# A change to a kernel

A Trainium2 kernel in Tile. Each change is traced through the code before it is run; then its result is given, and at the end why.

## The inputs

From the reference program:

~~~python
D_MODEL = 1024
BATCH = 1
SEQ = 2048
DEPTH = 1
DEC_BATCH = 8
DEC_SEQ = 16
PAST_LEN = 2048
CHUNK = 64
HEAD_DIM = 64
ATTN_WIDTH = D_MODEL // 2
N_Q_HEADS = ATTN_WIDTH // HEAD_DIM
N_KV_HEADS = 2
GROUP = N_Q_HEADS // N_KV_HEADS
KV_WIDTH = N_KV_HEADS * HEAD_DIM
WINDOW = 128
WINDOW_CHUNKS = WINDOW // CHUNK
CONV_CH = D_MODEL - ATTN_WIDTH
CONV_KERNEL = 31
D_FF = 4 * D_MODEL
PLE_DIM = 256
EPS = 1e-6
SPLITS = [ATTN_WIDTH, ATTN_WIDTH + KV_WIDTH, ATTN_WIDTH + 2 * KV_WIDTH, ATTN_WIDTH + 2 * KV_WIDTH + CONV_CH]
IN_WIDTH = ATTN_WIDTH + 2 * KV_WIDTH + 2 * CONV_CH
kernel_name = "hymba_swa_sink_conformer_stream_step"
_drawn_inputs = setup_inputs
def setup_inputs(seed: int = 0) -> dict:
    key = jax.random.key(seed)
    ks = jax.random.split(key, 32)
    f32 = jnp.float32
    def nrm(k, shape, scale):
        return jax.random.normal(k, shape, f32) * scale
    def gain(k, shape):
        return 1.0 + 0.05 * jax.random.normal(k, shape, f32)
    cache_rows = min(WINDOW, PAST_LEN)
    return {
        'x_prompt': nrm(ks[0], (BATCH, SEQ, D_MODEL), 1.0),
        'x_sample': nrm(ks[1], (DEC_BATCH, DEC_SEQ, D_MODEL), 1.0),
        'p_prompt': nrm(ks[2], (DEPTH, BATCH, SEQ, PLE_DIM), 1.0),
        'p_sample': nrm(ks[3], (DEPTH, DEC_BATCH, DEC_SEQ, PLE_DIM), 1.0),
        'cache_k': nrm(ks[4], (DEPTH, DEC_BATCH, cache_rows, N_KV_HEADS, HEAD_DIM), 1.0),
        'cache_v': nrm(ks[5], (DEPTH, DEC_BATCH, cache_rows, N_KV_HEADS, HEAD_DIM), 1.0),
        'state_conv': nrm(ks[6], (DEPTH, DEC_BATCH, CONV_KERNEL - 1, CONV_CH), 0.5),
        'norm_mix': gain(ks[7], (DEPTH, D_MODEL)),
        'w_in': nrm(ks[8], (DEPTH, D_MODEL, IN_WIDTH), D_MODEL ** -0.5),
        'sinks': nrm(ks[9], (DEPTH, N_Q_HEADS), 0.5),
        'conv_w': nrm(ks[10], (DEPTH, CONV_KERNEL, CONV_CH), CONV_KERNEL ** -0.5),
        'conv_b': nrm(ks[11], (DEPTH, CONV_CH), 0.02),
        'ln_g': gain(ks[12], (DEPTH, CONV_CH)),
        'ln_b': nrm(ks[13], (DEPTH, CONV_CH), 0.02),
        'attn_out_g': gain(ks[14], (DEPTH, ATTN_WIDTH)),
        'conv_out_g': gain(ks[15], (DEPTH, CONV_CH)),
        'w_out': nrm(ks[16], (DEPTH, D_MODEL, D_MODEL), D_MODEL ** -0.5),
        'norm_ffn': gain(ks[17], (DEPTH, D_MODEL)),
        'w_up': nrm(ks[18], (DEPTH, D_MODEL, D_FF), D_MODEL ** -0.5),
        'w_down': nrm(ks[19], (DEPTH, D_FF, D_MODEL), D_FF ** -0.5),
        'norm_ple': gain(ks[20], (DEPTH, D_MODEL)),
        'w_ple_gate': nrm(ks[21], (DEPTH, D_MODEL, D_MODEL), D_MODEL ** -0.5),
        'w_ple': nrm(ks[22], (DEPTH, PLE_DIM, D_MODEL), PLE_DIM ** -0.5),
        'final_norm': gain(ks[23], (D_MODEL,)),
    }
def setup_inputs(seed=0):
    import zlib
    import numpy as np
    out = dict(_drawn_inputs(seed))
    spreads = {}
    factors = {'sinks': 8.0, 'ln_b': 5.602, 'norm_ple': 26.329}
    for name, (base, spread) in spreads.items():
        noise = np.random.default_rng([zlib.crc32(name.encode()), seed]).standard_normal(out[name].shape)
        drawn = base * np.exp(spread * noise) if base else spread * noise
        out[name] = __import__('jax').numpy.asarray(drawn.astype(out[name].dtype))
    for name, factor in factors.items():
        out[name] = (out[name] * factor).astype(out[name].dtype)
    return out
~~~

## The kernel

This version passes the check below.

~~~python
from contextlib import ExitStack, contextmanager
import concourse.bass as bass
import concourse.tile as tile
from concourse import mybir
from concourse.bass_utils import run_bass_kernel_spmd
from concourse.masks import make_identity
F32 = mybir.dt.float32
F32R = mybir.dt.float32r
AF = mybir.ActivationFunctionType
ALU = mybir.AluOpType
AX = mybir.AxisListType
PSUM = bass.MemoryType.PSUM
DRAM = bass.MemoryType.DRAM
P = 128
D = 1024
KD = D // P
SEQ = 2048
NPT = SEQ // P
NT = NPT + 1
DB = 8
DS = 16
CC = 512
KC = 31
HALO = KC - 1
DFF = 4096
NFF = DFF // P
PLE = 256
EPS = 1e-6
ALN = 512
CH = 64
NCHUNK = SEQ // CH
CACHE = 128
SCALE = 0.125
A_BLOCKS = [[0, 1, 2], [3, 4, 5], [6, 7, 8], [9, 10, 11], [12, 13, 14], [15, 16]]
CONV_A = [([0], (3,)), ([1, 2, 3, 4], (2, 3)), ([5, 6, 7, 8], (3,))]
CONV_LATE = [([9, 10, 11, 12], (3,)), ([13, 14, 15, 16], (3,))]
A_STEPS = {1: 4, 2: 4, 3: 3, 4: 3}
B_STEPS = (2, 1)
LATE_C = 1
BEHIND = 300
B_BLOCKS = [[0, 1, 2]] + [[1 + 2 * i, 2 + 2 * i] for i in range(1, NPT // 2)]
F_BLOCKS = [[1, 2, 3, 4], [5, 6, 7, 8], [9, 10, 11, 12], [13, 14, 15], [16, 0]]
FB = 4
GRP = 4
NW, RAW, XNB = 8, 3, 4
UPB = 3
EARLY = 7
PRE, PREO = 3000, 600
NRM, NRM2 = "avaa", "vavp"
TAILC, TAILP = 26, 28
@contextmanager
def later(tc, by):
    tc.cur_priority += by
    yield
    tc.cur_priority -= by
def hymba_layer(tc, a):
    nc = tc.nc
    ctx = ExitStack()
    with ctx:
        build(ctx, tc, nc, a)
def build(ctx, tc, nc, a):
    def col(t):
        return t * P
    def y_rows(t):
        if t == 0:
            return a["y_sample"]
        return a["y_prompt"][(t - 1) * P:t * P, :]
    dram = ctx.enter_context(tc.tile_pool(name="dram", bufs=1, space=DRAM))
    H = dram.tile([P, KD, 2, NT * P], F32, name="H")
    M = [dram.tile([P, 8, P], F32, name=f"M{t}") for t in range(NT)]
    X1 = [dram.tile([P, D], F32, name=f"X1_{t}") for t in range(NT)]
    X2 = [dram.tile([P, D], F32, name=f"X2_{t}") for t in range(NT)]
    const = ctx.enter_context(tc.tile_pool(name="const", bufs=1))
    ident = const.tile([P, P], F32, name="ident")
    make_identity(nc, ident)
    mhalf = const.tile([P, 2], F32, name="mhalf")
    nc.vector.memset(mhalf, -0.5)
    ones = const.tile([P, 2], F32, name="ones")
    nc.vector.memset(ones, 1.0)
    def rstd(out, ss, inv, w=1):
        e = nc.gpsimd
        e.tensor_scalar(out, ss, inv, EPS, ALU.mult, ALU.add)
        e.tensor_tensor(out, out, mhalf[:, 0:w], ALU.pow)
    rs1 = const.tile([P, NT], F32, name="rs1")
    vec = const.tile([P, 173], F32, name="vec")
    g_mix, g_b = vec[:, 0:8], vec[:, 8:12]
    g_attn, g_conv, g_ffn, g_ple = vec[:, 20:24], vec[:, 24:28], vec[:, 28:36], vec[:, 36:44]
    sinkp, sinks = vec[:, 44:48], vec[:, 48:49]
    cw = vec[:, 49:173].rearrange("p (j c) -> p j c", c=4)
    lnr = const.tile([P, 2, CC], F32, name="lnr")
    ors = const.tile([P, NT, 2], F32, name="ors")
    nsink = const.tile([P, 5], F32, name="nsink")
    nsinkp, nsinks = nsink[:, 0:4], nsink[:, 4:5]
    def pool(stack, name, bufs=2, side="left", space=None):
        kw = dict(space=space) if space is not None else dict(side=side)
        return stack.enter_context(tc.tile_pool(name=name, bufs=bufs, reuse_waits="tile", **kw))
    def split(hi, lo, src, eng=None):
        nc.scalar.copy(hi, src)
        (eng or nc.gpsimd).tensor_tensor(lo, src, hi.bitcast(F32), ALU.subtract)
    wpool = pool(ctx, "wpool", NW)
    def weight(src, scale=None, lo_eng=None):
        raw = wpool.tile([P, D], F32, name="raw", bufs=RAW, align_bytes=ALN)
        nc.sync.dma_start(raw, src)
        w = wpool.tile([P, 2, D], F32R, name="w", align_bytes=ALN)
        if scale is None:
            split(w[:, 0], w[:, 1], raw, lo_eng)
        else:
            nc.scalar.activation(w[:, 0], raw, AF.Copy, scale=scale)
            nc.vector.scalar_tensor_tensor(w[:, 1], raw, scale, w[:, 0].bitcast(F32), ALU.mult, ALU.subtract)
        return w
    cpool = pool(ctx, "cpool")
    psc = pool(ctx, "psc", 1, space=PSUM)
    mix = ExitStack()
    upool = pool(mix, "upool", 1)
    U = [(upool if i < 2 else cpool).tile([P, 4, HALO + 512], F32, name=f"U{i}", bufs=1) for i in range(4)]
    US = upool.tile([P, 4, DB, HALO + DS], F32, name="US", bufs=1)
    nc.gpsimd.memset(U[0][:, :, 0:HALO], 0.0)
    def conv_post(accs, off, t):
        tp = psc.tile([P, CC], F32, name="c")
        for cb in range(4):
            nc.tensor.transpose(tp[:, cb * P:(cb + 1) * P], accs[cb][:, off:off + P], ident)
        st = cpool.tile([P, 6], F32, name="st")
        mv = cpool.tile([P, 2], F32, name="mv")
        nc.vector.bn_stats(st, tp)
        nc.vector.bn_aggr(mv, st)
        rs = cpool.tile([P, 1], F32, name="lrs")
        rstd(rs, mv[:, 1:2], 1.0)
        nc.vector.scalar_tensor_tensor(tp, tp, mv[:, 0:1], lnr[:, 0], ALU.subtract, ALU.mult)
        z = cpool.tile([P, CC], F32, name="z", bufs=1)
        nc.vector.scalar_tensor_tensor(z, tp, rs, lnr[:, 1], ALU.mult, ALU.add)
        nc.scalar.activation(tp, z, AF.Tanh)
        nc.vector.scalar_tensor_tensor(z, tp, 1.0, z, ALU.add, ALU.mult)
        ss = cpool.tile([P, 1], F32, name="lss")
        nc.scalar.activation(tp, z, AF.Square, accum_out=ss)
        rstd(ors[:, t, 1:2], ss, 1.0 / CC)
        zt = psc.tile([P, CC], F32, name="c")
        for cb in range(4):
            nc.tensor.transpose(zt[:, cb * P:(cb + 1) * P], z[:, cb * P:(cb + 1) * P], ident)
        zc = cpool.tile([P, 4, P], F32, name="zc", tag="z", bufs=1)
        nc.scalar.copy(zc.rearrange("p k n -> p (k n)"), zt)
        nc.sync.dma_start(M[t][:, 4:8, :], zc)
    def conv_steps(tiles, pcb):
        n = len(tiles) * P
        c0 = (tiles[0] - 1) * P
        def shape(x):
            return x[:, 0:n].rearrange("p (b s) -> p b s", b=DB) if tiles[0] == 0 else x[:, 0:n]
        tall = [cpool.tile([P, 512], F32, name="acc", bufs=4) for _ in range(4)]
        accs = [shape(x) for x in tall]
        def view(cb, j):
            if tiles[0] == 0:
                return US[:, cb, :, j:j + DS]
            return U[c0 // 512][:, cb, c0 % 512 + j:c0 % 512 + j + n]
        own = [(cb, j) for cb in range(4) if cb not in pcb for j in range(KC)]
        per = len(own) // KC
        for j in range(KC):
            for cb in pcb:
                w_, acc = cw[:, j, cb:cb + 1], accs[cb]
                if j == 0:
                    nc.gpsimd.tensor_scalar(acc, view(cb, j), w_, g_b[:, cb:cb + 1], ALU.mult, ALU.add)
                else:
                    t = shape(cpool.tile([P, 512], F32, name="tap", align_bytes=ALN))
                    nc.scalar.activation(t, view(cb, j), AF.Copy, scale=w_)
                    nc.gpsimd.tensor_tensor(acc, acc, t, ALU.add)
            for cb, i in own[j * per:(j + 1) * per]:
                w_ = cw[:, i, cb:cb + 1]
                if i == 0:
                    pacc = shape(psc.tile([P, CC], F32, name="c"))
                    nc.vector.tensor_scalar(pacc, view(cb, i), w_, g_b[:, cb:cb + 1], ALU.mult, ALU.add)
                else:
                    nc.vector.scalar_tensor_tensor(accs[cb] if i == KC - 1 else pacc, view(cb, i), w_, pacc,
                                                   ALU.mult, ALU.add)
            yield
        for i, t in enumerate(tiles):
            conv_post(tall, i * P, t)
            yield
    def steps(gen, k, *after):
        with ExitStack() as st:
            st.enter_context(later(tc, BEHIND))
            for i in after:
                st.enter_context(tc.issue_after(i.ins))
            for _ in range(k):
                next(gen, None)
    conv_a = (x for block in CONV_A for x in conv_steps(*block))
    conv_l = (x for block in CONV_LATE for x in conv_steps(*block))
    pa = ExitStack()
    apool = pool(pa, "apool", side="right")
    psa = pool(pa, "psa", space=PSUM)
    xt_q = {}
    def load_x(t):
        xt = apool.tile([P, D], F32, name="xt", bufs=3)
        nc.sync.dma_start(xt, a["x"][t])
        xt_q[t] = xt
    w_ag = [None] * 8
    def load_w_in(i, lo_eng=None):
        return weight(a["w_in"][i].rearrange("p k n -> p (k n)"), 0.5 if 6 <= i < 10 else None, lo_eng)
    def norm_tile(t, first):
        xt = xt_q.pop(t)
        xn = apool.tile([P, D], F32, name="xn", bufs=3)
        ss = apool.tile([P, 1], F32, name="ss", bufs=4)
        nc.scalar.activation(xn, xt, AF.Square, accum_out=ss)
        rs = apool.tile([P, 1], F32, name="rs", bufs=4)
        rstd(rs, ss, 1.0 / D)
        if first:
            nc.vector.tensor_scalar(xn, xt, rs, None, ALU.mult)
        else:
            nc.scalar.activation(xn, xt, AF.Copy, scale=rs)
        return xn
    def transpose_split(dst, xns, gain, ps, tag, bufs):
        n = len(xns) * P
        for k in range(KD):
            tp = ps.tile([P, 512], F32, name=tag, bufs=bufs)
            for i, xn in enumerate(xns):
                nc.tensor.transpose(tp[:, i * P:(i + 1) * P], xn[:, k * P:(k + 1) * P], ident)
            d = dst(k)
            nc.scalar.activation(d[:, 0, 0:n], tp[:, 0:n], AF.Copy, scale=gain[:, k:k + 1])
            nc.vector.scalar_tensor_tensor(d[:, 1, 0:n], tp[:, 0:n], gain[:, k:k + 1],
                                           d[:, 0, 0:n].bitcast(F32), ALU.mult, ALU.subtract)
    def proj(ps, w, act, n):
        i = 0
        for k in range(KD):
            m = act(k)
            for wp, ap_ in ((0, 0), (0, 1), (1, 0)):
                nc.tensor.matmul(ps, w(wp, k), m[:, ap_, 0:n], start=(i == 0), stop=(i == 3 * KD - 1))
                i += 1
    for t in A_BLOCKS[0]:
        load_x(t)
    nc.sync.dma_start(vec, a["vec"])
    xns0 = [norm_tile(t, True) for t in A_BLOCKS[0]]
    w_ag[0] = load_w_in(6)
    w_ag[4] = load_w_in(10, nc.vector)
    nc.sync.dma_start(lnr, a["lnr"].partition_broadcast(P))
    nc.gpsimd.tensor_scalar(lnr, lnr, 0.5, None, ALU.mult)
    nc.vector.tensor_scalar(nsink, vec[:, 44:49], -1.0, None, ALU.mult)
    for bi, tiles in enumerate(A_BLOCKS):
        n = len(tiles) * P
        for t in tiles if bi else ():
            load_x(t)
        xns = [norm_tile(t, False) for t in tiles] if bi else xns0
        hns = [apool.tile([P, 2, 2, 384], F32R, name="hn", bufs=7, align_bytes=ALN) for _ in range(KD // 2)]
        transpose_split(lambda k: hns[k // 2][:, k % 2], xns, g_mix, psa, "tr", 3)
        for k in range(0, KD, 2):
            nc.sync.dma_start(H[:, k:k + 2, :, col(tiles[0]):col(tiles[0]) + n],
                              hns[k // 2][:, :, :, 0:n].bitcast(F32))
        if bi == 0:
            for i in (1, 5, 2, 6, 3, 7):
                w_ag[i] = load_w_in(6 + i)
            usr = apool.tile([P, D], F32, name="xt", bufs=3)[:, 0:960].rearrange("p (c b r) -> p c b r", c=4, b=DB)
            nc.sync.dma_start(usr, a["state_t"])
            for cb in range(4):
                nc.scalar.copy(US[:, cb, :, 0:HALO], usr[:, cb])
        for cb in range(4):
            pa_ = psa.tile([P, 512], F32, name="mm", bufs=4)
            proj(pa_[:, 0:n], lambda wp, k: w_ag[cb][:, wp, k * P:(k + 1) * P], lambda k: hns[k // 2][:, k % 2], n)
            pg_ = psa.tile([P, 512], F32, name="mm", bufs=4)
            proj(pg_[:, 0:n], lambda wp, k: w_ag[4 + cb][:, wp, k * P:(k + 1) * P], lambda k: hns[k // 2][:, k % 2], n)
            th = apool.tile([P, 384], F32, name="tg", bufs=2)
            ta = nc.scalar.activation(th[:, 0:n], pg_[:, 0:n], AF.Tanh, scale=0.5)
            o = 0
            if tiles[0] == 0:
                glu = nc.vector.scalar_tensor_tensor(
                    US[:, cb, :, HALO:HALO + DS], th[:, 0:P].rearrange("p (b s) -> p b s", b=DB), 1.0,
                    pa_[:, 0:P].rearrange("p (b s) -> p b s", b=DB), ALU.add, ALU.mult)
                o = P
            while o < n:
                c0 = col(tiles[0]) + o - P
                w = min(n - o, 512 - c0 % 512)
                ub, c0 = U[c0 // 512], HALO + c0 % 512
                glu = nc.vector.scalar_tensor_tensor(ub[:, cb, c0:c0 + w], th[:, o:o + w], 1.0, pa_[:, o:o + w],
                                               ALU.add, ALU.mult)
                o += w
            steps(conv_a, A_STEPS.get(bi, 0), glu, ta)
        for t in tiles:
            if t in (4, 8, 12):
                nc.gpsimd.tensor_copy(U[t // 4][:, :, 0:HALO], U[t // 4 - 1][:, :, 512:512 + HALO])
    pa.close()
    pb = ExitStack()
    psmp = ExitStack()
    spool = pool(psmp, "spool", 1, side="right")
    kn = spool.tile([P, DB, DS], F32, name="kn")
    qb = spool.tile([P, DB, 2, 4, DS], F32, name="qb")
    vtn = spool.tile([P, P], F32, name="vtn")
    bpool = pool(pb, "bpool", side="right")
    psb = pool(pb, "psb", space=PSUM)
    def load_h(tiles):
        hns = []
        for k in range(KD):
            h = bpool.tile([P, 2, 384], F32R, name="hnb", bufs=8, align_bytes=ALN)
            n = len(tiles) * P
            ld = nc.sync.dma_start(h[:, :, 0:n].bitcast(F32), H[:, k, :, col(tiles[0]):col(tiles[0]) + n])
            hns.append(h)
        return hns, ld
    wq = {}
    with later(tc, -PRE):
        hns0 = load_h(B_BLOCKS[0])
        for i in (4, 5, 0, 1, 2, 3):
            wq[i] = load_w_in(i, nc.vector if i in (4, 0, 2) else None)
    VA = {}
    def softmax(pl, sps, nk, npair, negs, sk):
        mx = pl.tile([P, 4], F32, name="mx")
        g = npair // len(sps)
        for i, s in enumerate(sps):
            nc.vector.tensor_reduce(mx[:, i * g:(i + 1) * g], s, AX.X, ALU.max)
        nm = pl.tile([P, 4], F32, name="nm")
        nc.vector.scalar_tensor_tensor(nm[:, 0:npair], mx[:, 0:npair], -SCALE, negs, ALU.mult, ALU.min)
        pr_ = pl.tile([P, 4, 192], F32, name="pr")
        den = pl.tile([P, 4], F32, name="den")
        for i in range(npair):
            nc.scalar.activation(pr_[:, i, 0:nk], sps[i // g][:, i % g, :], AF.Exp,
                                 bias=nm[:, i:i + 1], scale=SCALE, accum_out=den[:, i:i + 1])
        es = pl.tile([P, 4], F32, name="es")
        nc.vector.tensor_tensor(es[:, 0:npair], nm[:, 0:npair], sk, ALU.add)
        ex = nc.scalar.activation(es[:, 0:npair], es[:, 0:npair], AF.Exp)
        nc.vector.tensor_tensor(den[:, 0:npair], den[:, 0:npair], es[:, 0:npair], ALU.add)
        rc = pl.tile([P, 4], F32, name="rc")
        return pr_, rc, (nc.vector.reciprocal(rc[:, 0:npair], den[:, 0:npair]), ex)
    def chunk_attention(c, qt, qi, kt, mta, moff):
        npv = min(c, 2) * CH
        nk = npv + CH
        k0 = P + qi * CH - npv
        sps = []
        for kv in range(2):
            s = psb.tile([P, 512], F32, name="s")
            sv = s[:, 0:384].rearrange("p (g n) -> p g n", g=2)
            for p in range(2):
                nc.tensor.matmul(sv[:, p, 0:nk],
                                 qt[kv * 64:(kv + 1) * 64, qi, 2 * p:2 * p + 2].rearrange("p j q -> p (j q)"),
                                 kt[kv * 64:(kv + 1) * 64, k0:k0 + nk], start=True, stop=True)
            sps.append(sv[:, :, 0:nk])
        pr_, rc, last = softmax(bpool, sps, nk, 4, nsinkp, sinkp)
        for i in range(4):
            pv, ri = pr_[:, i, 0:nk], rc[:, i:i + 1]
            e_ = (NRM2 if c >= TAILC else NRM)[i]
            if e_ == 'a':
                nc.scalar.activation(pv, pv, AF.Copy, scale=ri)
            else:
                (nc.gpsimd if e_ == 'p' else nc.vector).tensor_scalar(pv, pv, ri, None, ALU.mult)
        pts = []
        if npv:
            t1 = psb.tile([P, 512], F32, name="pt")
            for i in range(4):
                nc.tensor.transpose(t1[0:npv, i * P:(i + 1) * P], pr_[:, i, 0:npv], ident)
            p1 = bpool.tile([P, 4, P], F32, name="p1")
            nc.scalar.copy(p1[0:npv], t1[0:npv, :].rearrange("p (i r) -> p i r", i=4))
            pts.append((p1, VA[c - npv // CH], npv))
        t2 = psb.tile([P, 512], F32, name="pt")
        for i in range(4):
            nc.tensor.transpose(t2[0:CH, i * P:(i + 1) * P], pr_[:, i, npv:nk], ident)
        p2 = bpool.tile([P, 4, P], F32, name="p2")
        (nc.vector.tensor_copy if c >= TAILP else nc.scalar.copy)(p2[0:CH], t2[0:CH, :].rearrange("p (i r) -> p i r", i=4))
        pts.append((p2, VA[c], CH))
        o = psb.tile([P, 512], F32, name="o", bufs=1)
        for j, (pp, va, n) in enumerate(pts):
            for kv in range(2):
                nc.tensor.matmul(o[kv * 64:(kv + 1) * 64, kv * 256:(kv + 1) * 256], va[0:n, kv * 64:(kv + 1) * 64],
                                 pp[0:n, 2 * kv:2 * kv + 2].rearrange("k i r -> k (i r)"),
                                 start=(j == 0), stop=(j == len(pts) - 1))
        for kv in range(2):
            hv = slice(kv * 64, (kv + 1) * 64)
            nc.scalar.copy(mta[hv, :, moff:moff + CH],
                           o[hv, kv * 256:(kv + 1) * 256].rearrange("p (j q) -> p j q", j=4))
        return last
    mts = spool.tile([P, 4, P], F32, name="mts")
    def sample_batch(b):
        vc = bpool.tile([P, P], F32, name="vc")
        nc.sync.dma_start(vc, a["cache_vt"][:, b])
        ks = bpool.tile([P, CACHE + DS], F32, name="ks")
        nc.sync.dma_start(ks[:, 0:CACHE], a["cache_kt"][:, b])
        nc.scalar.copy(ks[:, CACHE:CACHE + DS], kn[:, b])
        tp = psb.tile([P, 512], F32, name="pt")
        nc.tensor.transpose(tp[0:DS, 0:P], vtn[:, b * DS:(b + 1) * DS], ident)
        vn = bpool.tile([P, P], F32, name="vn")
        nc.scalar.copy(vn[0:DS], tp[0:DS, 0:P])
        s = psb.tile([P, 512], F32, name="s")
        nc.tensor.matmul(s[:, 0:CACHE + DS], qb[:, b].rearrange("p v j s -> p (v j s)"), ks, start=True, stop=True)
        pr_, rc, _ = softmax(bpool, [s[:, 0:CACHE + DS].rearrange("p (g n) -> p g n", g=1)], CACHE + DS, 1,
                          nsinks, sinks)
        tp = psb.tile([P, 512], F32, name="pt")
        nc.tensor.transpose(tp[:, 0:P], pr_[:, 0, 0:CACHE], ident)
        nc.tensor.transpose(tp[0:DS, P:2 * P], pr_[:, 0, CACHE:CACHE + DS], ident)
        p1 = bpool.tile([P, 4, P], F32, name="p1")
        nc.scalar.copy(p1[:, 0, :], tp[:, 0:P])
        nc.scalar.copy(p1[0:DS, 1, :], tp[0:DS, P:2 * P])
        o = psb.tile([P, 512], F32, name="o", bufs=1)
        nc.tensor.matmul(o[:, 0:P], p1[:, 0, :], vc, start=True, stop=False)
        nc.tensor.matmul(o[:, 0:P], p1[0:DS, 1, :], vn[0:DS], start=False, stop=True)
        on = bpool.tile([P, P], F32, name="on")
        nc.vector.tensor_scalar(on, o[:, 0:P], rc[:, 0:1], None, ALU.mult)
        ot = psb.tile([P, 512], F32, name="pt")
        nc.tensor.transpose(ot[:, 0:P], on, ident)
        for kv in range(2):
            nc.scalar.copy(
                mts[kv * 64:(kv + 1) * 64, :, b * DS:(b + 1) * DS],
                ot[kv * 64:(kv + 1) * 64, kv * 64:(kv + 1) * 64].rearrange("p (j s) -> p j s", j=4))
    def attn_stat(t, mta):
        sq = psb.tile([P, 512], F32, name="pt").rearrange("p (j n) -> p j n", j=4)
        nc.scalar.activation(sq, mta, AF.Square)
        sr = bpool.tile([P, P], F32, name="sra", bufs=1)
        nc.vector.tensor_reduce(sr, sq.rearrange("p j n -> p n j"), AX.X, ALU.add)
        st = psb.tile([P, 512], F32, name="pt")
        nc.tensor.matmul(st[:, 0:1], sr, ones[:, 0:1], start=True, stop=True)
        nc.vector.tensor_scalar(ors[:, t, 0:1], st[:, 0:1], 1.0 / CC, EPS, ALU.mult, ALU.add)
        nc.gpsimd.tensor_tensor(ors[:, t, 0:1], ors[:, t, 0:1], mhalf[:, 0:1], ALU.pow)
    nc.gpsimd.memset(qb, 0.0)
    for bi, tiles in enumerate(B_BLOCKS):
        n = len(tiles) * P
        hns, ld = load_h(tiles) if bi else hns0
        o = P if tiles[0] == 0 else 0
        pos = col(tiles[0]) + o - P
        qt = bpool.tile([P, 4, 4, CH], F32, name="qt")
        kt_n = bpool.tile([P, P + 256], F32, name="kt")
        vt_n = bpool.tile([P, CH + 256], F32, name="vt")
        if pos:
            nc.scalar.copy(kt_n[:, 0:P], kt[:, 256:256 + P])
            nc.scalar.copy(vt_n[:, 0:CH], vt[:, 256:256 + CH])
        kt, vt = kt_n, vt_n
        for i in (4, 5, 0, 1, 2, 3):
            ps = psb.tile([P, 512], F32, name="mm")
            proj(ps[:, 0:n], lambda wp, k: wq[i][:, wp, k * P:(k + 1) * P], lambda k: hns[k], n)
            src = ps[:, o:n]
            if i < 4:
                dst = qt[:, :, i, :]
                src = src.rearrange("p (c q) -> p c q", q=CH)
            elif i == 4:
                dst = kt[:, P:P + 256]
            else:
                dst = vt[:, CH:CH + 256]
            nc.scalar.copy(dst, src)
            if o:
                src = ps[:, 0:P].rearrange("p (b s) -> p b s", b=DB)
                if i == 4:
                    nc.vector.tensor_copy(kn, src)
                elif i == 5:
                    nc.vector.tensor_copy(vtn, ps[:, 0:P])
                else:
                    for kv in range(2):
                        hf_ = slice(kv * 64, (kv + 1) * 64)
                        nc.vector.tensor_copy(qb[hf_, :, kv, i, :], src[hf_])
        if o:
            nc.sync.dma_start(a["new_k_sample"].rearrange("p (b s) -> p b s", b=DB), kn)
            nc.sync.dma_start(a["new_v_sample"], vtn)
        n -= o
        c0 = pos // CH
        nch = n // CH
        for c in range(max(c0 - 1, 0), c0 + nch):
            w = P if c < c0 + nch - 1 else CH
            tp = psb.tile([P, 512], F32, name="pt")
            nc.tensor.transpose(tp[0:w, 0:P], vt[:, CH + (c - c0) * CH:CH + (c - c0) * CH + w], ident)
            va = bpool.tile([P, P], F32, name="va", bufs=5)
            nc.scalar.copy(va[0:w, :], tp[0:w, 0:P])
            VA[c] = va
        if bi == len(B_BLOCKS) - 1:
            nc.sync.dma_start(a["new_v_prompt"], vt[:, CH + P:CH + 256])
            nc.sync.dma_start(a["new_k_prompt"], kt[:, 256:256 + P])
        if bi == 3:
            nc.sync.dma_start(a["new_conv_sample"], US[:, :, :, DS:DS + HALO])
            nc.sync.dma_start(a["new_conv_prompt"], U[3][:, :, 512:512 + HALO])
        for i in range(nch):
            if i % 2 == 0:
                mta = bpool.tile([P, 4, P], F32, name="mta")
            late = chunk_attention(c0 + i, qt, i, kt, mta, i % 2 * CH)
            steps(conv_a, B_STEPS[i % 2], *late)
            if i == 1:
                sample_batch(bi)
            if i % 2:
                nc.sync.dma_start(M[1 + (c0 + i) // 2][:, 0:4, :], mta)
                attn_stat(1 + (c0 + i) // 2, mta)
    nc.sync.dma_start(M[0][:, 0:4, :], mts)
    attn_stat(0, mts)
    wo = [None] * KD
    def load_wo():
        for k in range(KD):
            g = g_attn[:, k:k + 1] if k < 4 else g_conv[:, k - 4:k - 3]
            wo[k] = weight(a["w_out"][k * P:(k + 1) * P, :], g)
    with later(tc, -PREO), tc.issue_after(ld.ins):
        load_wo()
    def residual(t, nh, xt, acc, h, ss):
        xs = xt[:, nh * 512:(nh + 1) * 512]
        nc.vector.scalar_tensor_tensor(xs, acc, ors[:, t, h:h + 1], xs, ALU.mult, ALU.add)
        if h:
            nc.scalar.activation(acc, xs, AF.Square, accum_out=ss[:, nh:nh + 1])
    def c_end(t, xt, ss):
        nc.sync.dma_start(X1[t], xt)
        nc.gpsimd.tensor_tensor(ss[:, 0:1], ss[:, 0:1], ss[:, 1:2], ALU.add)
        rstd(rs1[:, t:t + 1], ss[:, 0:1], 1.0 / D)
    def c_tile(t, ps_, mt, xt, ms, acct):
        nc.sync.dma_start(mt, M[t])
        nc.sync.dma_start(xt, a["x"][t])
        for i, m in enumerate(ms):
            split(m[:, 0], m[:, 1], mt[:, 2 * i:2 * i + 2])
        ss = cpool.tile([P, 2], F32, name="oss")
        for nh in range(2):
            for h in range(2):
                ps = ps_.tile([P, 512], F32, name="acc", **acct)
                i = 0
                for k in range(4 * h, 4 * h + 4):
                    for ap_, wp in ((0, 0), (0, 1), (1, 0)):
                        nc.tensor.matmul(ps, ms[k // 2][:, ap_, k % 2, :], wo[k][:, wp, nh * 512:(nh + 1) * 512],
                                         start=(i == 0), stop=(i == 11))
                        i += 1
                residual(t, nh, xt, ps, h, ss)
        c_end(t, xt, ss)
    C_EARLY = F_BLOCKS[0] + F_BLOCKS[1] + [0]
    for i, t in enumerate(C_EARLY[:EARLY]):
        if i % 2 == 0:
            xe = upool.tile([P, 2, D], F32, name="xe", tag=f"U{i // 2 % 2}", bufs=1)
        c_tile(t, psb, upool.tile([P, 8, P], F32, name="mte", tag="US", bufs=1), xe[:, i % 2],
               [bpool.tile([P, 2, 2, P], F32R, name="mse", tag="hnb", bufs=8, align_bytes=ALN) for _ in range(4)],
               dict(tag="mm"))
    pb.close()
    mix.close()
    pfl = ExitStack()
    hpool = pool(pfl, "hpool", 1)
    pc = ExitStack()
    opool = pool(pc, "opool", side="right")
    ps2 = pool(pc, "ps2", space=PSUM)
    hfs = {}
    def mlp_front(bi, ps, tag, bufs):
        tiles = F_BLOCKS[bi]
        hf = hpool.tile([P, KD, 2, FB * P], F32R, name="hf", align_bytes=ALN)
        hfs[bi] = hf
        xns = []
        for t in tiles:
            xn = hpool.tile([P, D], F32, name="xnf", bufs=XNB)
            nc.sync.dma_start(xn, X1[t])
            nc.vector.tensor_scalar(xn, xn, rs1[:, t:t + 1], None, ALU.mult)
            xns.append(xn)
        transpose_split(lambda k: hf[:, k, :, 0:len(tiles) * P], xns, g_ffn, ps, tag, bufs)
    for t in C_EARLY[EARLY:]:
        c_tile(t, ps2, opool.tile([P, 8, P], F32, name="mt"), opool.tile([P, D], F32, name="xc"),
               [opool.tile([P, 2, 2, P], F32R, name="ms", bufs=8, align_bytes=ALN) for _ in range(4)], dict(bufs=4))
        if t == F_BLOCKS[1][-1]:
            mlp_front(0, ps2, "sp", 2)
    pc.close()
    psmp.close()
    pf = ExitStack()
    fpool = pool(pf, "fpool", side="right")
    psf = pool(pf, "psf", 4, space=PSUM)
    def up_ps(name):
        return psf.tile([P, 512], F32, name=name, tag="up", bufs=UPB)
    def c_late_front(t):
        mt = hpool.tile([P, 8, P], F32, name="mtl", tag="xnf", bufs=XNB)
        xt = hpool.tile([P, D], F32, name="xcl", tag="xnf", bufs=XNB)
        nc.sync.dma_start(mt, M[t])
        nc.sync.dma_start(xt, a["x"][t])
        ms = []
        for h in range(2):
            m = fpool.tile([P, 2, 4, P], F32R, name="msl", tag="ht", bufs=GRP + 2, align_bytes=ALN)
            split(m[:, 0], m[:, 1], mt[:, 4 * h:4 * h + 4])
            ms.append(m)
        return xt, ms
    def c_late_half(t, h, xt, ms, ss):
        pd = [psf.tile([P, 512], F32, name="accl", tag="d") for _ in range(2)]
        i = 0
        for k in range(4):
            for ap_, wp in ((0, 0), (0, 1), (1, 0)):
                for nh in range(2):
                    nc.tensor.matmul(pd[nh], ms[h][:, ap_, k, :], wo[4 * h + k][:, wp, nh * 512:(nh + 1) * 512],
                                     start=(i == 0), stop=(i == 11))
                i += 1
        for nh in range(2):
            residual(t, nh, xt, pd[nh], h, ss)
    def c_late(tiles):
        load_wo()
        for i in range(0, len(tiles), 2):
            pair = [(t, *c_late_front(t), fpool.tile([P, 2], F32, name="osl", bufs=3)) for t in tiles[i:i + 2]]
            for h in range(2):
                for t, xt, ms, ss in pair:
                    c_late_half(t, h, xt, ms, ss)
            for t, xt, ms, ss in pair:
                c_end(t, xt, ss)
    def ple_front(t):
        x2 = fpool.tile([P, D], F32, name="x2", tag="accf", bufs=FB)
        nc.sync.dma_start(x2, X2[t])
        pe = cpool.tile([P, PLE], F32, name="pe", tag="acc", bufs=4)
        nc.sync.dma_start(pe, a["pt"][t])
        xn = hpool.tile([P, D], F32, name="xng", tag="xnf", bufs=XNB)
        ss = fpool.tile([P, 1], F32, name="fss", bufs=3)
        nc.scalar.activation(xn, x2, AF.Square, accum_out=ss)
        rs = fpool.tile([P, 1], F32, name="frs", bufs=3)
        rstd(rs, ss, 1.0 / D)
        nc.vector.tensor_scalar(xn, x2, rs, None, ALU.mult)
        xg = [fpool.tile([P, D], F32R, name="xg", tag="ht", bufs=GRP + 2, align_bytes=ALN) for _ in range(2)]
        xp = cpool.tile([P, 2, PLE], F32R, name="xp", tag="tap", align_bytes=ALN)
        split(xp[:, 0], xp[:, 1], pe)
        for q, nk in ((0, 4), (4, 4)):
            tp = up_ps("tr")
            for i in range(nk):
                nc.tensor.transpose(tp[:, i * P:(i + 1) * P], xn[:, (q + i) * P:(q + i + 1) * P], ident)
            sl = slice(q * P, (q + nk) * P)
            nc.scalar.copy(xg[0][:, sl], tp[:, 0:nk * P])
            nc.vector.tensor_tensor(xg[1][:, sl], tp[:, 0:nk * P], xg[0][:, sl].bitcast(F32), ALU.subtract)
        return x2, xg, xp
    order = [t for b in F_BLOCKS for t in b]
    wg, fr = [], {}
    fn = cpool.tile([P, D], F32, name="fn", tag="U2", bufs=1)
    nc.sync.dma_start(fn, a["final_norm"].partition_broadcast(P))
    def ple_start():
        wgh = hpool.tile([P, FB, 2, D], F32R, name="wgh", tag="hf", align_bytes=ALN)
        with later(tc, -PRE):
            for k in range(KD + 2):
                src = a["w_ple_gate"][k * P:(k + 1) * P, :] if k < KD else a["w_ple"][(k - KD) * P:(k - KD + 1) * P, :]
                g = g_ple[:, k:k + 1] if k < KD else 0.5
                if k < 5 or k == KD + 1:
                    w = weight(src, g)
                else:
                    w = wgh[:, k - 5]
                    raw = wpool.tile([P, D], F32, name="raw", bufs=RAW, align_bytes=ALN)
                    nc.sync.dma_start(raw, src)
                    nc.scalar.activation(w[:, 0], raw, AF.Copy, scale=g)
                    nc.vector.scalar_tensor_tensor(w[:, 1], raw, g, w[:, 0].bitcast(F32), ALU.mult, ALU.subtract)
                wg.append(w)
        fr[0] = ple_front(order[0])
    for bi, tiles in enumerate(F_BLOCKS):
        n = len(tiles) * P
        hf = hfs.pop(bi)
        accs = []
        for t in tiles:
            acc = fpool.tile([P, D], F32, name="accf", bufs=FB)
            nc.sync.dma_start(acc, X1[t])
            accs.append(acc)
        for g in range(NFF // GRP):
            last = g == NFF // GRP - 1
            if last and bi == LATE_C:
                c_late([t for b in F_BLOCKS[bi + 1:] for t in b if t])
            hts, wds = [], []
            for f in range(g * GRP, (g + 1) * GRP):
                wu = weight(a["w_up"][f].rearrange("p k n -> p (k n)"))
                wd = weight(a["w_down"][f * P:(f + 1) * P, :], None, nc.vector if f % 4 >= len(tiles) else None)
                wds.append(wd)
                ht = fpool.tile([P, 2, FB * P], F32R, name="ht", bufs=GRP + 2, align_bytes=ALN)
                hts.append(ht)
                ps = up_ps("up")
                proj(ps[:, 0:n], lambda wp, k: wu[:, wp, k * P:(k + 1) * P], lambda k: hf[:, k], n)
                r = fpool.tile([P, 512], F32, name="relu", bufs=2)
                nc.scalar.activation(r[:, 0:n], ps[:, 0:n], AF.Relu)
                sq = nc.scalar.activation(ht[:, 0, 0:n], r[:, 0:n], AF.Square)
                nc.vector.scalar_tensor_tensor(ps[:, 0:n], ps[:, 0:n], 0.0, r[:, 0:n], ALU.max, ALU.mult)
                hs = nc.vector.tensor_tensor(ht[:, 1, 0:n], ps[:, 0:n], ht[:, 0, 0:n].bitcast(F32), ALU.subtract)
                if f % 2:
                    steps(conv_l, 1, hs, sq)
            if last:
                if bi + 1 < len(F_BLOCKS):
                    mlp_front(bi + 1, psf, "up", UPB)
                else:
                    ple_start()
            for i, t in enumerate(tiles):
                pd = [psf.tile([P, 512], F32, name="d") for _ in range(2)]
                j = 0
                for f in range(GRP):
                    for hp, wp in ((0, 0), (0, 1), (1, 0)):
                        for nh in range(2):
                            nc.tensor.matmul(pd[nh], hts[f][:, hp, i * P:(i + 1) * P],
                                             wds[f][:, wp, nh * 512:(nh + 1) * 512],
                                             start=(j == 0), stop=(j == 3 * GRP - 1))
                        j += 1
                for nh in range(2):
                    xs = accs[i][:, nh * 512:(nh + 1) * 512]
                    ad = nc.vector.tensor_tensor(xs, pd[nh], xs, ALU.add)
                steps(conv_l, 1, ad, sq)
        for i, t in enumerate(tiles):
            nc.sync.dma_start(X2[t], accs[i])
    def ple_back(t, x2, xg, xp):
        ss = fpool.tile([P, 2], F32, name="gss", bufs=2)
        rs = fpool.tile([P, 2], F32, name="grs", bufs=2)
        yt = hpool.tile([P, D], F32, name="yt", tag="xnf", bufs=XNB)
        h0, h1 = slice(0, 512), slice(512, 1024)
        for nh, ns in enumerate((h0, h1)):
            pg = psf.tile([P, 512], F32, name="pg", tag="d")
            i = 0
            for k in range(KD):
                for ap_, wp in ((0, 0), (0, 1), (1, 0)):
                    nc.tensor.matmul(pg, xg[ap_][:, k * P:(k + 1) * P], wg[k][:, wp, ns],
                                     start=(i == 0), stop=(i == 3 * KD - 1))
                    i += 1
            pq = psf.tile([P, 512], F32, name="pq", tag="d")
            i = 0
            for k in range(2):
                for ap_, wp in ((0, 0), (0, 1), (1, 0)):
                    nc.tensor.matmul(pq, xp[:, ap_, k * P:(k + 1) * P], wg[KD + k][:, wp, ns],
                                     start=(i == 0), stop=(i == 5))
                    i += 1
            th = fpool.tile([P, 512], F32, name="thg", tag="relu", bufs=2)
            nc.scalar.activation(th, pg, AF.Tanh, scale=0.5)
            nc.vector.scalar_tensor_tensor(th, th, 1.0, pq, ALU.add, ALU.mult)
            nc.vector.tensor_tensor(x2[:, ns], x2[:, ns], th, ALU.add)
            nc.scalar.activation(th, x2[:, ns], AF.Square, accum_out=ss[:, nh:nh + 1])
            if nh == 0:
                nc.gpsimd.tensor_scalar(rs[:, 0:1], ss[:, 0:1], 1.0 / D, EPS, ALU.mult, ALU.add)
                nc.gpsimd.tensor_tensor(yt[:, h0], x2[:, h0], fn[:, h0], ALU.mult)
        nc.gpsimd.tensor_scalar(rs[:, 1:2], ss[:, 1:2], 1.0 / D, rs[:, 0:1], ALU.mult, ALU.add)
        nc.gpsimd.tensor_tensor(rs[:, 1:2], rs[:, 1:2], mhalf[:, 0:1], ALU.pow)
        nc.vector.scalar_tensor_tensor(yt[:, h1], x2[:, h1], rs[:, 1:2], fn[:, h1], ALU.mult, ALU.mult)
        nc.scalar.activation(yt[:, h0], yt[:, h0], AF.Copy, scale=rs[:, 1:2])
        for ns in (h0, h1):
            nc.sync.dma_start(y_rows(t)[:, ns], yt[:, ns])
    for i, t in enumerate(order):
        if i + 1 < NT:
            fr[i + 1] = ple_front(order[i + 1])
        ple_back(t, *fr.pop(i))
    pf.close()
    pfl.close()
_OUTS = [
    ("y_prompt", (SEQ, D)),
    ("y_sample", (DB * DS, D)),
    ("new_k_prompt", (P, CACHE)),
    ("new_v_prompt", (P, CACHE)),
    ("new_conv_prompt", (P, 4, HALO)),
    ("new_k_sample", (P, DB * DS)),
    ("new_v_sample", (P, DB * DS)),
    ("new_conv_sample", (P, 4, DB, HALO)),
]
def layout_in(inputs):
    import numpy as np
    g = {k: np.asarray(v) for k, v in inputs.items()}
    c = np.ascontiguousarray
    def cols(v):
        return v.reshape(-1, P).T
    def heads(v):
        return v.reshape(2, 4, 64, -1).transpose(1, 0, 2, 3).reshape(512, -1)
    w_in, w_out, sinks = g["w_in"][0], g["w_out"][0], g["sinks"][0]
    vec = np.concatenate([
        cols(g["norm_mix"][0]), cols(g["conv_b"][0]), cols(g["ln_g"][0]), cols(g["ln_b"][0]),
        heads(g["attn_out_g"][0]).reshape(4, P).T, cols(g["conv_out_g"][0]),
        cols(g["norm_ffn"][0]), cols(g["norm_ple"][0]),
        np.repeat(sinks.reshape(4, 2).T, 64, axis=0), np.repeat(sinks, 16)[:, None],
        g["conv_w"][0].reshape(KC * 4, P).T,
    ], axis=1)
    return {
        "x": c(np.concatenate([g["x_sample"].reshape(1, P, D), g["x_prompt"].reshape(NPT, P, D)])),
        "pt": c(np.concatenate([g["p_sample"].reshape(1, P, 2, P), g["p_prompt"].reshape(NPT, P, 2, P)])
                .transpose(0, 3, 2, 1)).reshape(NT, P, PLE),
        "vec": c(vec),
        "w_in": c(np.concatenate([heads(w_in[:, 0:512].T).T, w_in[:, 512:]], axis=1)
                  .reshape(KD, P, 14, P).transpose(2, 1, 0, 3)),
        "state_t": c(g["state_conv"][0].reshape(DB, HALO, 4, P).transpose(3, 2, 0, 1)),
        "cache_kt": c(g["cache_k"][0].reshape(DB, CACHE, P).transpose(2, 0, 1)),
        "cache_vt": c(g["cache_v"][0].reshape(DB, CACHE, P).transpose(1, 0, 2)),
        "w_out": c(np.concatenate([heads(w_out[0:512]), w_out[512:]])),
        "w_up": c(g["w_up"][0].reshape(KD, P, NFF, P).transpose(2, 1, 0, 3)),
        "w_down": c(g["w_down"][0]),
        "lnr": c(np.stack([g["ln_g"][0].reshape(-1), g["ln_b"][0].reshape(-1)])),
        "w_ple_gate": c(g["w_ple_gate"][0]),
        "w_ple": c(g["w_ple"][0]),
        "final_norm": c(g["final_norm"]),
    }
def layout_out(o):
    return (
        o["y_prompt"].reshape(1, SEQ, D),
        o["y_sample"].reshape(DB, DS, D),
        o["new_k_prompt"].T.reshape(1, 1, CACHE, 2, 64),
        o["new_v_prompt"].T.reshape(1, 1, CACHE, 2, 64),
        o["new_conv_prompt"].transpose(2, 1, 0).reshape(1, 1, HALO, CC),
        o["new_k_sample"].T.reshape(1, DB, DS, 2, 64),
        o["new_v_sample"].T.reshape(1, DB, DS, 2, 64),
        o["new_conv_sample"].transpose(2, 3, 1, 0).reshape(1, DB, HALO, CC),
    )
def kernel(**inputs):
    import numpy as np
    import concourse.bacc as bacc
    nc = bacc.Bacc("TRN2", target_bir_lowering=False, num_devices=1)
    arrays, aps = {}, {}
    for name, arr in layout_in(inputs).items():
        arrays["in_" + name] = arr
        aps[name] = nc.dram_tensor("in_" + name, arr.shape, mybir.dt.from_np(arr.dtype), kind="ExternalInput").ap()
    for name, shape in _OUTS:
        aps[name] = nc.dram_tensor("out_" + name, shape, F32, kind="ExternalOutput").ap()
    with tile.TileContext(nc, schedule_with_timeline_sim=True) as tc:
        hymba_layer(tc, aps)
    r = run_bass_kernel_spmd(nc, [arrays], core_ids=[0])
    got = layout_out({name: np.asarray(r.results[0]["out_" + name]) for name, _ in _OUTS})
    return tuple(np.ascontiguousarray(v) for v in got)
~~~

## The check

Each version is built for the chip and then run in the instruction-level simulator with its race detector on. The run must end, and the outputs must be finite and agree with the reference within bounds. A version can fail by a data race, a semaphore race, a deadlock, NaN or inf, wrong values, a read of memory that it has not written, or a refusal by the build. The simulator fills memory that was never written with NaN and refuses most reads of bytes that still belong to an earlier tile. Tile gives a tile its slot at its first write; tiles of one tag take their slots in the order in which the code first writes them, while other ready work may be reordered; a deadlock over slots is found when the kernel is built.

## Change 1, to the kernel above

~~~diff
--- before.py
+++ after.py
@@ -295,7 +295,7 @@
         for i in (4, 5, 0, 1, 2, 3):
             wq[i] = load_w_in(i, nc.vector if i in (4, 0, 2) else None)
     VA = {}
-    def softmax(pl, sps, nk, npair, negs, sk):
+    def softmax(pl, sps, nk, npair, negs, sk, off=0):
         mx = pl.tile([P, 4], F32, name="mx")
         g = npair // len(sps)
         for i, s in enumerate(sps):
@@ -305,7 +305,7 @@
         pr_ = pl.tile([P, 4, 192], F32, name="pr")
         den = pl.tile([P, 4], F32, name="den")
         for i in range(npair):
-            nc.scalar.activation(pr_[:, i, 0:nk], sps[i // g][:, i % g, :], AF.Exp,
+            nc.scalar.activation(pr_[:, i, off:off + nk], sps[i // g][:, i % g, :], AF.Exp,
                                  bias=nm[:, i:i + 1], scale=SCALE, accum_out=den[:, i:i + 1])
         es = pl.tile([P, 4], F32, name="es")
         nc.vector.tensor_tensor(es[:, 0:npair], nm[:, 0:npair], sk, ALU.add)
@@ -326,38 +326,45 @@
                                  qt[kv * 64:(kv + 1) * 64, qi, 2 * p:2 * p + 2].rearrange("p j q -> p (j q)"),
                                  kt[kv * 64:(kv + 1) * 64, k0:k0 + nk], start=True, stop=True)
             sps.append(sv[:, :, 0:nk])
-        pr_, rc, last = softmax(bpool, sps, nk, 4, nsinkp, sinkp)
+        pr_, rc, last = softmax(bpool, sps, nk, 4, nsinkp, sinkp, P - npv if npv else 0)
+        if 0 < npv < P:
+            nc.gpsimd.memset(pr_[:, :, 0:P - npv], 0.0)
+        npv = P if npv else 0
+        nk = npv + CH
+        own = bpool.tile([P, 4, CH], F32, name="own")
         for i in range(4):
-            pv, ri = pr_[:, i, 0:nk], rc[:, i:i + 1]
-            e_ = (NRM2 if c >= TAILC else NRM)[i]
-            if e_ == 'a':
-                nc.scalar.activation(pv, pv, AF.Copy, scale=ri)
-            else:
-                (nc.gpsimd if e_ == 'p' else nc.vector).tensor_scalar(pv, pv, ri, None, ALU.mult)
-        pts = []
+            ri = rc[:, i:i + 1]
+            nc.vector.tensor_scalar(own[:, i], pr_[:, i, npv:nk], ri, None, ALU.mult)
+            if npv:
+                pv = pr_[:, i, 0:npv]
+                e_ = (NRM2 if c >= TAILC else NRM)[i]
+                if e_ == 'a':
+                    nc.scalar.activation(pv, pv, AF.Copy, scale=ri)
+                else:
+                    (nc.gpsimd if e_ == 'p' else nc.vector).tensor_scalar(pv, pv, ri, None, ALU.mult)
         if npv:
             t1 = psb.tile([P, 512], F32, name="pt")
             for i in range(4):
                 nc.tensor.transpose(t1[0:npv, i * P:(i + 1) * P], pr_[:, i, 0:npv], ident)
             p1 = bpool.tile([P, 4, P], F32, name="p1")
             nc.scalar.copy(p1[0:npv], t1[0:npv, :].rearrange("p (i r) -> p i r", i=4))
-            pts.append((p1, VA[c - npv // CH], npv))
         t2 = psb.tile([P, 512], F32, name="pt")
-        for i in range(4):
-            nc.tensor.transpose(t2[0:CH, i * P:(i + 1) * P], pr_[:, i, npv:nk], ident)
-        p2 = bpool.tile([P, 4, P], F32, name="p2")
-        (nc.vector.tensor_copy if c >= TAILP else nc.scalar.copy)(p2[0:CH], t2[0:CH, :].rearrange("p (i r) -> p i r", i=4))
-        pts.append((p2, VA[c], CH))
-        o = psb.tile([P, 512], F32, name="o", bufs=1)
-        for j, (pp, va, n) in enumerate(pts):
+        for kv in range(2):
+            nc.tensor.transpose(t2[:, kv * P:(kv + 1) * P], own[:, 2 * kv:2 * kv + 2].rearrange("p i n -> p (i n)"), ident)
+        p2 = bpool.tile([P, 2, P], F32, name="p2")
+        (nc.vector.tensor_copy if c >= TAILP else nc.scalar.copy)(p2, t2[:, 0:2 * P].rearrange("p (i r) -> p i r", i=2))
+        os_ = [psb.tile([P, 512], F32, name="o", bufs=1), psb.tile([P, 512], F32, name="o2", tag="pt")]
+        for i, o in enumerate(os_):
+            for kv in range(2) if npv else ():
+                nc.tensor.matmul(o[kv * 64:(kv + 1) * 64, 0:P], VA[c - 2][0:npv, kv * 64:(kv + 1) * 64],
+                                 p1[0:npv, 2 * kv + i], start=True, stop=False)
+        for i, o in enumerate(os_):
+            rows = slice(i * CH, (i + 1) * CH)
             for kv in range(2):
-                nc.tensor.matmul(o[kv * 64:(kv + 1) * 64, kv * 256:(kv + 1) * 256], va[0:n, kv * 64:(kv + 1) * 64],
-                                 pp[0:n, 2 * kv:2 * kv + 2].rearrange("k i r -> k (i r)"),
-                                 start=(j == 0), stop=(j == len(pts) - 1))
-        for kv in range(2):
-            hv = slice(kv * 64, (kv + 1) * 64)
-            nc.scalar.copy(mta[hv, :, moff:moff + CH],
-                           o[hv, kv * 256:(kv + 1) * 256].rearrange("p (j q) -> p j q", j=4))
+                nc.tensor.matmul(o[kv * 64:(kv + 1) * 64, 0:P], VA[c - i][rows, kv * 64:(kv + 1) * 64], p2[rows, kv],
+                                 start=(npv == 0), stop=True)
+        for i, o in enumerate(os_):
+            nc.scalar.copy(mta[:, 2 * i:2 * i + 2, moff:moff + CH], o[:, 0:P].rearrange("p (j q) -> p j q", j=2))
         return last
     mts = spool.tile([P, 4, P], F32, name="mts")
     def sample_batch(b):
@@ -412,6 +419,8 @@
         if pos:
             nc.scalar.copy(kt_n[:, 0:P], kt[:, 256:256 + P])
             nc.scalar.copy(vt_n[:, 0:CH], vt[:, 256:256 + CH])
+        else:
+            nc.gpsimd.memset(vt_n[:, 0:CH], 0.0)
         kt, vt = kt_n, vt_n
         for i in (4, 5, 0, 1, 2, 3):
             ps = psb.tile([P, 512], F32, name="mm")
@@ -441,7 +450,7 @@
         n -= o
         c0 = pos // CH
         nch = n // CH
-        for c in range(max(c0 - 1, 0), c0 + nch):
+        for c in range(c0 - 1, c0 + nch):
             w = P if c < c0 + nch - 1 else CH
             tp = psb.tile([P, 512], F32, name="pt")
             nc.tensor.transpose(tp[0:w, 0:P], vt[:, CH + (c - c0) * CH:CH + (c - c0) * CH + w], ident)
~~~

### Trace

1. Hunks in order.
- `softmax` gains `off`; the Exp writes `pr_[:, i, off:off+nk]` of the [128,4,192] tile, tag "pr".
- `chunk_attention`: `off = P - npv` when `npv` is nonzero; a GpSimd memset of `pr_[:, :, 0:P-npv]`; `npv` is forced to 128 or 0; new SBUF tile `own` [128,4,64]; `t2` takes two 128×128 transposes; `p2` becomes [128,2,128]; a second output tile `o2` under PSUM tag "pt"; new matmuls read `VA[c-2]` and `VA[c-i][rows]`; `mta` is written by two copies.
- Block 0 memsets `vt_n[:, 0:CH]`.
- The VA loop starts at `c0 - 1`, which adds `VA[-1]` in block 0.

2. `pr_` coverage.
- c=0: `npv=0`, `off=0`, Exp writes 0:64, `own` reads 0:64.
- c=1: `npv=64`, `nk=128`, `off=64`, Exp writes 64:192, the memset writes 0:64. Afterwards `npv=128`, `nk=192`; `own` reads 128:192 and `t1` reads 0:128, all written.
- c=2 to 31: `off=0`, Exp writes 0:192.
- `den` is accumulated in the Exp, so the zeros do not enter it. The memset is GpSimd on SBUF, which is legal.

3. What each VA holds. `VA[c]` is the transpose of `vt[:, CH+(c-c0)*CH : +w]`, with `w=128` except for the last entry of a block, where `w=64`. Rows 0:64 are chunk c and rows 64:128 are chunk c+1.
- Block 0: `pos=0`, `c0=0`, `n=256`, `nch=4`, c runs -1..3. `VA[-1]` comes from `vt[:, 0:128]`: memset zeros, then chunk 0.
- Block 1: tiles [3,4], `pos=256`, `c0=4`, c runs 3..7; `VA[3]` is rebuilt with 128 rows. `VA[7]` has 64.
- Last block: `c0=28`, c runs 27..31.

4. Are all VA reads inside written rows and on the right chunk?
- Chunk c reads `VA[c-2][0:128]` (chunks c-2, c-1), `VA[c][0:64]` (chunk c) and `VA[c-1][64:128]` (chunk c).
- c=0: `VA[0][0:64]`, `VA[-1][64:128]`; the `VA[-2]` loop is empty because `npv=0`.
- c=1: `VA[-1][0:128]` is zeros and chunk 0, matching `pr_` columns of zeros and chunk 0.
- c=4: `VA[2]` has 128 rows (2 < 3), `VA[3]` is the rebuilt one.
- c=7: `VA[7][0:64]`, `VA[6][64:128]`, `VA[5]`. The 64-row entry is read only in rows 0:64.
No read leaves the written rows.

5. Slots of tag "va", `bufs=5`. Block 0 now makes five tiles (-1,0,1,2,3), which fit. Block 1 writes 3',4,5,6,7 in order, and chunk 4 needs the old `VA[2]` alive. Slots: 3' needs one of -1,0,1,3 released; -1 is last read by chunk 1, 0 by chunk 2, 1 and old 3 by chunk 3. So four slots free up, for 3',4,5,6, and `VA[7]` needs a fifth, held by `VA[2]` until chunk 4 runs. The passing code has the same pattern from block 1 to block 2 (five tiles, `VA[c0-2]` alive), but that alone does not settle it, since the use of "pt" has changed. Step 6 follows it.

6. Does the wait of `VA[7]` close a cycle through tag "pt"? `psb` has the default `bufs=2`, so "pt" has two slots. The order of first writes in block 1 is `tp` for 3',4,5,6,7, then chunk 4's `t1`, `t2`, `o2`. `tp(7)` is written and holds slot A until `nc.scalar.copy(va[0:w, :], tp...)`, which needs a "va" slot, which needs chunk 4's last read of `VA[2]`. Only slot B remains for chunk 4.
- Passing code: `t1` takes B, is copied to `p1`, released; the matmul into `o` (own tag) reads `VA[2]`. `t2` takes B after `t1`. `VA[2]` is released and `tp(7)` drains.
- Changed code: `t1` takes B, released after the `p1` copy. `t2` takes B, released after the `p2` copy; it needs only `own`, not VA. `o2` takes B; its first write is the matmul on `VA[2]` and `p1`, the last reader of `VA[2]`. `VA[2]` is released and the `VA[7]` copy runs.
- `p1`, `p2` and `own` have two slots each, released by chunk 3's matmuls, which need nothing of block 1.
The chain runs through one slot without a cycle. Tags "va" and "pt" each keep their write order; the `p1` and `p2` copies may pass the blocked `va` copy as other ready work. Blocks 2 to 7 repeat this.

7. Later "pt" users. `o2` is released by its `mta` copy, after matmuls on `VA[3']` rows 64:128, already built. `sample_batch` and `attn_stat` follow in code order and `attn_stat` reads `mta` only after both `o2` tiles are drained. No new PSUM tag exists: mm 2, s 2, pt 2, o 1 and `psc` 1 make 8 banks as before.

8. Head mapping. Pair index of `pr_` is `2*kv + p`; its rows are (j, q) for heads 2p, 2p+1. `t2[:, kv*128:]` is the transpose of `own[:, 2kv:2kv+2]`, so partitions 0:64 hold keys of p=0 and 64:128 keys of p=1. `p2[rows, kv]` with i=p is the right slice. `os_[i][kv*64:, 0:128]` holds pair i of group kv with columns (j, q), and goes to `mta[:, 2i:2i+2]`, the same place as the old `(i r)` layout with j=4. Both parts are scaled by `rc[:, i]`.

9. Accumulation bits. In each of `o` and `o2`, kv=0 writes partitions 0:64 and kv=1 writes 64:128. The Trainium skill's page "PSUM — Partial Sum Buffer" states that a first matmul clears the bits only on the quadrants it writes, so the kv=1 start leaves the kv=0 group intact. With `npv=0` the single matmul carries `start=True`. Each tile owns its bank.

10. Row tiles, the PSUM conflict question. The second loop uses K=64: i=0 has both operands at partitions 0:64, i=1 at 64:128. The Trainium skill's page "TensorE: Matmul & The Clock Gate" requires the row position to match the operands' start partition; `VA[c-1][64:128]` and `p2[64:128]` both start at 64. The PSUM page warns that different row tiles of one tiling mode collide in one bank and quadrant. The two K=64 row tiles write different banks, `o` and `o2`. Within `o2`, the K=128 matmul at rows 0:128 precedes the K=64 matmul at rows 64:128 on the same quadrants; their rows overlap, and two matmuls into `o` lie between. The passing code already ran K=128 then K=64 at row 0 into `o`; here the second starts at row 64. The overlap of array rows means they are not disjoint row tiles, and matmuls complete in program order per the TensorE page. How the detector classes this pair is not visible. Neighbouring transposes into "pt" banks are separated by the slot release through a ScalarE or VectorE copy.

11. Space. `own` adds 2 × 1024 B per partition; `p2` falls from 2 × 2048 to 2 × 1024 B. The net is zero. No semaphores are written by hand, and the memset on `vt_n` precedes its transpose as a tracked dependency.

12. Weighing. No unwritten read, no slot cycle, no space growth and no mapping error follows from the printed lines. The riskiest new access is `VA[c - i][rows, ...]` at partitions 64:128, closed by the `c0 - 1` loop start with the `vt_n` memset, and by the separate bank of `o2` under `tag="pt"`. Remaining risks, both only possible: a build-time deadlock on the single free "pt" slot of step 6, and a bank-conflict report for the pair in step 10. The forecast is a pass.

Verdict before the run: it passes the check (chance of passing: 72 in 100).

### Result

The version passed the check. It also gave the right result on a Trainium2 chip.

## Why change 1 passed

A near version failed with a data race:

~~~text
PsumBankConflict: PSUM bank conflict (core 0): PE WRITE(o_2670) and the earlier PE WRITE(o_2670) both use PSUM bank 7, partitions 0-31, and nothing orders them: the earlier instruction is PE instruction #1493 and engine PE is only synchronized with PE instructions through #1482. PSUM collision: two Tensor Engine matmuls from different row tiles (stationary operands at SBUF partitions 0 and 64, tiling mode 64x64) write the same PSUM bank quadrant (partitions 0-63 and 0-63) without ordering. The PE array runs different row tiles of one tiling mode concurrently; on trn2 this is NRT error 1004 (PSUM_COLLISION) at 4 or more fp32 columns per matmul and silently wrong sums at 1-2 columns.
[cut]
~~~

From that version to this one (the hunks that bear on the fault; 2 others are left out):

~~~diff
--- before.py
+++ after.py
@@ -327,5 +327,9 @@
                                  kt[kv * 64:(kv + 1) * 64, k0:k0 + nk], start=True, stop=True)
             sps.append(sv[:, :, 0:nk])
-        pr_, rc, last = softmax(bpool, sps, nk, 4, nsinkp, sinkp)
+        pr_, rc, last = softmax(bpool, sps, nk, 4, nsinkp, sinkp, P - npv if npv else 0)
+        if 0 < npv < P:
+            nc.gpsimd.memset(pr_[:, :, 0:P - npv], 0.0)
+        npv = P if npv else 0
+        nk = npv + CH
         own = bpool.tile([P, 4, CH], F32, name="own")
         for i in range(4):
@@ -350,19 +354,16 @@
         p2 = bpool.tile([P, 2, P], F32, name="p2")
         (nc.vector.tensor_copy if c >= TAILP else nc.scalar.copy)(p2, t2[:, 0:2 * P].rearrange("p (i r) -> p i r", i=2))
-        o = psb.tile([P, 512], F32, name="o", bufs=1)
-        for kv in range(2) if npv else ():
-            nc.tensor.matmul(o[kv * 64:(kv + 1) * 64, kv * 256:(kv + 1) * 256],
-                             VA[c - npv // CH][0:npv, kv * 64:(kv + 1) * 64],
-                             p1[0:npv, 2 * kv:2 * kv + 2].rearrange("k i r -> k (i r)"), start=True, stop=False)
-        for i in range(2):
+        os_ = [psb.tile([P, 512], F32, name="o", bufs=1), psb.tile([P, 512], F32, name="o2", tag="pt")]
+        for i, o in enumerate(os_):
+            for kv in range(2) if npv else ():
+                nc.tensor.matmul(o[kv * 64:(kv + 1) * 64, 0:P], VA[c - 2][0:npv, kv * 64:(kv + 1) * 64],
+                                 p1[0:npv, 2 * kv + i], start=True, stop=False)
+        for i, o in enumerate(os_):
             rows = slice(i * CH, (i + 1) * CH)
             for kv in range(2):
-                nc.tensor.matmul(o[kv * 64:(kv + 1) * 64, (2 * kv + i) * P:(2 * kv + i + 1) * P],
-                                 VA[c - i][rows, kv * 64:(kv + 1) * 64], p2[rows, kv],
+                nc.tensor.matmul(o[kv * 64:(kv + 1) * 64, 0:P], VA[c - i][rows, kv * 64:(kv + 1) * 64], p2[rows, kv],
                                  start=(npv == 0), stop=True)
-        for kv in range(2):
-            hv = slice(kv * 64, (kv + 1) * 64)
-            nc.scalar.copy(mta[hv, :, moff:moff + CH],
-                           o[hv, kv * 256:(kv + 1) * 256].rearrange("p (j q) -> p j q", j=4))
+        for i, o in enumerate(os_):
+            nc.scalar.copy(mta[:, 2 * i:2 * i + 2, moff:moff + CH], o[:, 0:P].rearrange("p (j q) -> p j q", j=2))
         return last
     mts = spool.tile([P, 4, P], F32, name="mts")
~~~

The weak place is the own-chunk loop. For `i=0` both operands start at partition 0 and for `i=1` at partition 64, with K=64 and 64 output partitions: two row tiles of the 64x64 mode. The near version sent both into one tile, `o[kv * 64:(kv + 1) * 64, (2 * kv + i) * P:...]`. For `kv=0` that is partitions 0:64 of one bank, at columns 0:128 and 128:256. The message reports this: `o_2670`, bank 7, "stationary operands at SBUF partitions 0 and 64". It does not name the chunk; likely chunk 0.

The rule stands in the message and in the Trainium skill's page "PSUM — Partial Sum Buffer", which agree: different row tiles of one tiling mode must not write one bank and quadrant unordered, whatever the columns.

`os_ = [... name="o", bufs=1), ... name="o2", tag="pt")]` gives each row tile its own bank. `npv = P if npv else 0` closes the remaining case. Unpadded, chunk 1 would open `o2` with K=64 at row 0 and continue with K=64 at row 64 (not run). Padded, that first matmul has K=128, a different tiling mode.

In the kernel before the change, every matmul into `chunk_attention`'s `o` started at row 0 (`va[0:n, ...]`). The chip run of change 1 also gave the right result.

The trace in hindsight. Step 10 decided it: the two K=64 row tiles write `o` and `o2`. It took the K=128 opener of `o2` as given and did not credit the padding of chunk 1 for it.

Step 6 has two false details. "its first write is … the last reader of `VA[2]`": the first write is the `kv=0` matmul, and the last reader is the `kv=1` matmul. "released by chunk 3's matmuls": with two slots, chunk 2's readers already free one for chunk 4.

Step 10 left the detector's treatment of the K=128/K=64 pair open. The pass settles that doubt and the "pt" deadlock doubt of step 6.

To carry over. When a change moves matmul operands to start at partition 64, list every matmul into each PSUM tile with its K and start row, edge trips included. No two row tiles of one tiling mode may share a bank and quadrant without ordering.
